# A change to a kernel

A Trainium2 kernel in raw Bass. Each change is traced through the code before it is run; then its result is given, and at the end why.

## The inputs

From the reference program:

~~~python
D_MODEL = 1024
BATCH = 1
SEQ = 512
DEPTH = 1
ATTN_GROUPS = ((128, 1), (512, 4), (2048, 16))
ATTN_HEADS_PER_GROUP = 8
ATTN_HEAD_DIM = 64
ATTN_BLOCK = 128
N_ATTN_HEADS = len(ATTN_GROUPS) * ATTN_HEADS_PER_GROUP
ATTN_QKV_WIDTH = 3 * N_ATTN_HEADS * ATTN_HEAD_DIM
ATTN_OUT = ATTN_HEADS_PER_GROUP * ATTN_HEAD_DIM
GLA_HEADS = 4
GLA_DK = D_MODEL // 2
GLA_DV = D_MODEL
GLA_HK = GLA_DK // GLA_HEADS
GLA_HV = GLA_DV // GLA_HEADS
GLA_GATE_RANK = 16
GLA_TAU = 16.0
GLA_CHUNK = 64
D_FF = 4 * D_MODEL
N_BRANCHES = 2
EPS = 1e-6
_IN_SIZES = (ATTN_QKV_WIDTH, GLA_DK, GLA_DK, GLA_DV, GLA_DV, GLA_GATE_RANK, N_BRANCHES * D_MODEL)
D_IN = sum(_IN_SIZES)
_IN_OFFSETS = tuple(int(v) for v in np.cumsum(_IN_SIZES)[:-1])
DEPTH_2 = 2
HEAD_DIM = 64
A_Q_HEADS = 8
A_KV_HEADS = 2
A_GROUP = A_Q_HEADS // A_KV_HEADS
A_WINDOW = 128
A_BLOCK = 128
B_HEADS = 8
GRID_W = 64
NA_KH = 8
NA_KW = 16
RET_HEADS = 8
RET_DK = D_MODEL // RET_HEADS
RET_DV = 2 * D_MODEL // RET_HEADS
def setup_inputs(seed=0):
    out = dict(first_inputs(seed))
    for name, value in second_inputs(seed + 1).items():
        if name != "x":
            out[name + "_2"] = value
    return out
def setup_inputs(seed=0):
    import zlib
    import numpy as np
    out = dict(_drawn_inputs(seed))
    spreads = {}
    factors = {'norm1_g': 2.944,
     'attn_q_norm_g': 8.0,
     'attn_k_norm_g': 8.0,
     'gla_gate_bias': 3.038,
     'gla_out_norm_g': 6.776,
     'branch_gate_bias': 3.499,
     'norm2_g': 2.709,
     'attn_norm_e_2': 8.0,
     'q_norm_a_2': 8.0,
     'k_norm_a_2': 8.0,
     'sink_a_2': 4.782,
     'q_norm_b_2': 8.0,
     'k_norm_b_2': 8.0,
     'rpb_b_2': 38.458,
     'ret_norm_o_2': 4.055,
     'ret_gn_o_2': 27.605,
     'mlp_norm_2': 2.72}
    for name, (base, spread) in spreads.items():
        noise = np.random.default_rng([zlib.crc32(name.encode()), seed]).standard_normal(out[name].shape)
        drawn = base * np.exp(spread * noise) if base else spread * noise
        out[name] = __import__('jax').numpy.asarray(drawn.astype(out[name].dtype))
    for name, factor in factors.items():
        out[name] = (out[name] * factor).astype(out[name].dtype)
    return out
~~~

## The kernel

This version passes the check below. Parts that the changes do not touch are left out, as marked.

~~~python
from contextlib import ExitStack
import concourse.bass as bass
from concourse import mybir
F32 = mybir.dt.float32
F32R = mybir.dt.float32r
ALU = mybir.AluOpType
ACT = mybir.ActivationFunctionType
AX = mybir.AxisListType
P = 128
SEQ = 512
D = 1024
KD = D // P
NT = SEQ // P
# ... lines 14 to 18 left out
E = 64
QKV = 3 * 24 * E
# ... lines 21 to 41 left out
def plan():
# ... lines 43 to 58 left out
    def ff(i, w1, w2, row):
        steps[f"ff{i}"] = len(units)
        for f in range(FB):
            for j in range(KD):
                units.append(("up", w1, row, f * D + P * j, KD, j))
# ... lines 64 to 80 left out
        s = 4 * p
        out = [[("att", "dil", s, 1)], [("att", "dil", s, 0)], [("att", "dil", s, 2), ("att", "dil", s, 3)]]
        for i in range(s + 1, s + 4):
            out += [[("att", "dil", i, 0), ("att", "dil", i, 1)], [("att", "dil", i, 2), ("att", "dil", i, 3)]]
        return out
    todo = [(s, [("mask",)] if i == 1 else None) for i, s in enumerate(three(0))]
    for p in range(1, 4):
        todo += zip(three(p), dilated(p - 1))
    q = dilated(3)
    todo += zip(gates(0), [q[0] + q[1]] + q[2:])
    todo += [(("copy", w, 0, PA, KD, ("pa", 0)), [("att", "dil", 16, 1)])]
    gla = [[[("gla", h, i), ("gla", h, i + 1)] for i in range(0, 12, 2)] for h in range(4)]
    for h in range(1, 4):
        gla[h][0] = [("gla", h, 0), ("gla", h - 1, 12), ("gla", h, 1), ("gla", h - 1, 13)]
        gla[h][1].append(("gla", h - 1, 14))
        gla[h - 1][5].insert(1, ("gla", h, -1))
    gla[3] += [[("gla", 3, 12), ("gla", 3, 13)], [("gla", 3, 14)]]
    todo += zip([("branch", "w_attn_branch", 0, P * j, 4, (0, j)) for j in range(KD)],
                [("pa",), None, ("lg", 0), ("lg", 1), None, ("lg", 2), None, ("lg", 3)])
    todo += zip(gla_head(0), [("sums", i) for i in range(4)] + [None, ("gla", 0, -1)])
    for h in range(1, 4):
        todo += zip(gla_head(h), gla[h - 1])
    todo += zip(gates(1), gla[3])
    todo += [(("branch", "w_gla_branch", 0, P * j, KD, (1, j)), None) for j in range(KD)]
    todo += [(("mix", "w_out", 0, P * j, KD, j), None) for j in range(KD)]
    pipeline("l1", todo)
    ff(0, "w_ff_up", "w_ff_down", 0)
    w = "w_in_e_2"
    def pair(p):
        return [("head", w, 0, QB + P * p, KD, ("b", "q", p)), ("head", w, 0, KB + P * p, KD, ("b", "k", p)),
                ("turn", w, 0, VB + P * p, KD, ("b", p))]
    def w_out_e(half):
        return [("down", "w_out_e_2", 512 * half, P * j, 4, j) for j in range(KD)]
    specs = [("head", w, 0, QA + P * i, KD, ("a", "q", i)) for i in range(4)]
    specs[1:1] = [("head", w, 0, KA, KD, ("a", "k", 0)), ("turn", w, 0, VA, KD, ("a", 0))]
    todo = [(specs[0], None), (specs[1], ("bias",)), (specs[2], None)]
    even = [("att", "even", i) for i in range(32 + 3)]
    ends = [0, 1, 3, 5, 7, 9, 11, 13, 15, 16, 19, 21, 23, 24, 26, 28]
    todo += [(s, even[ends[i]:ends[i + 1]]) for i, s in enumerate(specs[3:] + pair(0) + pair(1) + pair(2) + pair(3))]
    todo += beside(w_out_e(0), even[28:])
    todo += [(s, None) for s in w_out_e(1)]
    pipeline("l2", todo)
    ff(1, "w_mlp_in_2", "w_mlp_out_2", 0)
    def head(h):
        w = "w_in_o_2"
        return ([("copy", w, 0, P * h, KD, ("q", h)), ("copy", w, 0, D + P * h, KD, ("k", h))]
                + [("turn", w, 0, 2 * D + 2 * P * h + P * i, KD, (h, i)) for i in range(2)]
                + [("silu", w, 0, 4 * D + 2 * P * h + P * i, KD, (h, i)) for i in range(2)])
    ret = [[("ret", h, i) for i in range(6)] for h in range(HEADS)]
    todo = list(zip(head(0), [None] + [("rates", i) for i in range(4)] + [None]))
    for h in range(1, 5):
        todo += zip(head(h), ret[h - 1])
    todo += zip([("down", "w_out_o_2", 0, P * j, KD, j) for j in range(KD)], ret[4][:4] + [None] * 4)
    todo += zip(head(5), ret[4][4:] + [None] * 4)
    todo += zip(head(6), ret[5])
# ... lines 136 to 142 stand in the diff
    return units, steps
def build(nc, a, out, units, steps):
    with ExitStack() as ctx:
        def sb(name, shape, dt=F32):
            return ctx.enter_context(nc.sbuf_tensor(name, shape, dt))
        def sem(name):
            return ctx.enter_context(nc.semaphore(name))
        x = sb("x", [P, KD, SEQ])
        raw = sb("raw", [P, 4, KD, P])
        whi = sb("whi", [P, 4, KD, P], F32R)
        wlo = sb("wlo", [P, 4, KD, P], F32R)
        hhi = sb("hhi", [P, KD, SEQ], F32R)
        hlo = sb("hlo", [P, KD, SEQ], F32R)
        uhi = sb("uhi", [P, KD, SEQ], F32R)
        ulo = sb("ulo", [P, KD, SEQ], F32R)
        stage = sb("stage", [P, 2, SEQ])
        tmp = sb("tmp", [P, 2, SEQ])
        ident = sb("ident", [P, P])
        ones = sb("ones", [P, P])
        bones = sb("bones", [P, P], F32R)
        ones_r = sb("ones_r", [P, P], F32R)
        vec = sb("vec", [P, VALL])
        const = sb("const", [P, 4])
        rstd = sb("rstd", [P, SEQ])[:, :]
        nbias = sb("nbias", [P, 16])
        arena = sb("arena", [P, 17000])
        squares = stage[:, 0, :]
        bones_in = arena[:, 16800:16800 + P]
        psum = ctx.enter_context(nc.psum_tensor("psum", [P, 8, 512], F32))
        MB = psum[:, 7, :]
        eps = const[:, 0:1]
        def gain(name, k, tiles=0):
            c = VEC[name][0] + k
            return vec[:, c:c + 1]
        raw_in = [sem(f"raw_in{i}") for i in range(4)]
        hi_done, lo_done = sem("hi_done"), sem("lo_done")
        unit_done, evacuated, posted = sem("unit_done"), sem("evacuated"), sem("posted")
        x_in, vec_in = [sem(f"x_in{i}") for i in range(KD)], sem("vec_in")
        const_done, vec_ready = sem("const_done"), sem("vec_ready")
        dve_step, act_step = sem("dve_step"), sem("act_step")
        norm_sq, norm_sum, norm_total, norm_rstd = sem("norm_sq"), sem("norm_sum"), sem("norm_total"), sem("norm_rstd")
        norm_hi, norm_lo = sem("norm_hi"), sem("norm_lo")
        head_sq, up_hi, gate_abs = sem("head_sq"), sem("up_hi"), sem("gate_abs")
        head_low, bones_ready = sem("head_low"), sem("bones_ready")
        gate_ln, gate_log, gate_exp = sem("gate_ln"), sem("gate_log"), sem("gate_exp")
        out_done = sem("out_done")
        NORMS = [("l1", "norm1_g", 0), ("ff0", "norm2_g", 0), ("l2", "attn_norm_e_2", 0), ("ff1", "mlp_norm_2", 0),
                 ("l3", "ret_norm_o_2", 0), ("ff2", "mlp_norm_2", KD)]
        ORDER = {n[0]: i for i, n in enumerate(NORMS)}
        def first(name):
            return steps[name] if name.startswith("ff") else steps[name][0][0]
        shared = [u for u, s in enumerate(units) if s[0] in ("turn", "head")]
        shared_before = {u: shared[i - 1] if i else None for i, u in enumerate(shared)}
        CONSTS = 8
        HALVINGS = (64, 32, 16, 8, 4, 2, 1)
        ARENA = 17000
        UNIT_OF = {s[:4]: u for u, s in enumerate(units)}
        XB = psum[:, 6, :]
# ... lines 201 to 256 left out
        updates = [psum[:, 2, 0:256], psum[:, 3, 0:256], MB[:, 0:256]]
# ... lines 258 to 286 left out
        att_hi, att_lo, att_part = sem("att_hi"), sem("att_lo"), sem("att_part")
        items = []
# ... lines 289 to 292 left out
        pa_parts, up_parts = uhi[:, 4, :], uhi[:, 5, :]
        parts_zero, pa_hi, up_hi_w, parts_ready = sem("parts_zero"), sem("pa_hi"), sem("up_hi_w"), sem("parts_ready")
        def square_sum(operand, h):
            hi, lo = operand
            return hi[:, 2 * (h % 4), :], lo[:, 2 * (h % 4), :]
        WHOLE = 4
        RETU = {h: i for i, h in enumerate(h for h in range(HEADS) if h != WHOLE)}
        SPLIT_NORMS = {n: i for i, n in enumerate(ORDER[s] for s in ("ff0", "l2", "ff1", "l3", "ff2"))}
        norm_sum_hi, norm_sum_lo = sem("norm_sum_hi"), sem("norm_sum_lo")
        HALF = [slice(0, 64), slice(64, P)]
        run_at["dil"] = len(items)
        for p in range(HEADS // 2):
            buf = p % 2
            for n in range(NT):
                lo = max(n - 1, 0)
                w0, w1 = (n + 1 - lo) * P, 32 * (n + 1)
                items.append(dict(run="dil", kind="dil", p=p, n=n, lo=lo, w0=w0, w1=w1, width=w0 + 2 * w1, at=0,
                                  q=d_q[buf].rearrange("p g (j l) -> p g j l", j=4), k=d_k[buf],
                                  v=d_v[buf].rearrange("p t (g c) -> p t g c", g=GROUPS),
                                  unit=UNIT_OF["turn", "w_in", 0, 4096 + P * p]))
        def windowed(p):
            for n in range(NT):
                lo, hi = max(n - 1, 0), min(n + 2, NT)
                kv = p // 2
                items.append(dict(
                    run="even", kind="win", p=p, n=n, width=(hi - lo) * P, at=0, q=e_q[:, p, P * n:P * n + P],
                    k=[(e_k if kv == i else e_k2)[HALF[i], P * lo:P * hi] for i in range(2)],
                    bias=win_bias[:, :, P * (lo - n + 1):P * (hi - n + 1)],
                    blocks=[(slice(0, P), [e_v[:, b, E * kv:E * kv + E]] * 2) for b in range(lo, hi)],
                    unit=max(UNIT_OF["turn", "w_in_e_2", 0, VA], UNIT_OF["head", "w_in_e_2", 0, QA + P * p])))
        def neighbours(p):
            for n in range(NT):
                lo, hi = max(P * n - 64, 0), min(P * n + 192, SEQ)
                bias = near_first if n == 0 else near_last if n == NT - 1 else near_bias
                rows = [slice(64, P) if n == 0 else slice(0, P), slice(0, 64) if n == NT - 1 else slice(0, P)]
                v = n_v[p % 2]
                items.append(dict(
                    run="even", kind="near", p=p, n=n, width=hi - lo, at=64 if n == 0 else 0,
                    q=n_q[p % 2][:, P * n:P * n + P], k=[n_k[p % 2][HALF[i], lo:hi] for i in range(2)],
                    bias=bias[:, 2 * p:2 * p + 2, :],
                    blocks=[(rows[b], [v[rows[b], (n + b) % NT, E * i:E * i + E] for i in range(2)]) for b in range(2)],
                    unit=UNIT_OF["turn", "w_in_e_2", 0, VB + P * p]))
        run_at["even"] = len(items)
        for what, p in ((windowed, 0), (windowed, 1), (windowed, 2), (neighbours, 0), (neighbours, 1), (windowed, 3),
                        (neighbours, 2), (neighbours, 3)):
            what(p)
        run_n = {r: sum(it["run"] == r for it in items) for r in run_at}
        for it in items:
            it["ps"], it["pts"] = (e_p, e_pt) if it["run"] != "dil" else (d_p, d_pt)
        def done_items(kind, pairs):
            return max(i for i, it in enumerate(items) if it["kind"] == kind and it["p"] < pairs) + 1
        def probabilities(g):
            it = items[g]
            p = it["ps"][g % len(it["ps"])]
            return p[:, :, it["at"]:it["at"] + it["width"]]
# ... lines 348 to 355 stand in the diff
            if it["kind"] == "dil":
                return (operand[:, p, P * n:P * n + P].rearrange("p (i j) -> p j i", j=4),
                        src.rearrange("p (j i) -> p j i", j=4))
            o = operand[:, 4 + p, :].rearrange("p (r c) -> p c r", r=8)[:, 16 * n:16 * n + 16, :]
            return o, src.rearrange("p (c r) -> p c r", r=8)
        GL = 8
        TURNS = {u: i for i, u in enumerate(u for u, s in enumerate(units) if s[0] == "turn")}
        HEADU = {u: i for i, u in enumerate(u for u, s in enumerate(units) if s[0] == "head")}
        GATES = ("silu", "sigmoid")
        GATEU = {u: i for i, u in enumerate(u for u, s in enumerate(units) if s[0] in GATES)}
        EVACU = {u: i for i, u in enumerate(u for u, s in enumerate(units) if s[0] in ("turn", "head", "up") + GATES)}
        UPU = {u: i for i, u in enumerate(u for u, s in enumerate(units) if s[0] == "up")}
        OPENING = 5
        def bank(u):
            return psum[:, 5 if u == 2 else u % 2, :]
        def put_off(prev, u):
            if prev is None:
                return False
            gate = units[prev][0] in GATES and not (units[u][0] == "copy" and units[u][5][0] == "gq")
            return gate or prev in HEADU
        first_operand, second_operand = (hhi, hlo), (uhi, ulo)
        def normed(n):
            return first_operand if n == 0 else second_operand
        def head_squares(u):
            hi, lo = first_operand if units[u][5][0] in ("a", "b") else second_operand
            return hi[:, KD - 1, :], lo[:, KD - 1, :]
        block = ctx.enter_context(nc.Block())
        @block.sync
        def _(sp):
            def load(u, more=0, block=None):
                kt = units[u][4]
                if u >= 4:
                    sp.wait_ge(hi_done, u - 3 + more)
                    sp.wait_ge(lo_done, u - 3 + more)
                src = a["packed"][u] if block is None else a["packed"][bass.ds(block, 1)].rearrange("a p c -> (a p) c")
                sp.dma_start(raw[:, u % 4, 0:kt, :], src[:, 0:kt * P].rearrange("p (k c) -> p k c", k=kt))\
                  .then_inc(raw_in[u % 4], 16)
            def static(name):
                for u, _, _ in steps[name]:
                    if u is not None and u >= 4:
                        load(u)
            def ff(i):
                with sp.Fori(0, FB) as f:
                    for j in range(16):
                        load(steps[f"ff{i}"] + j, f * 16, steps[f"ff{i}"] + j + f * 16)
            load(0)
            for k in range(KD):
                sp.dma_start(x[:, k, :], a["xt"][:, k, :]).then_inc(x_in[k], 16)
            for u in range(1, 4):
                load(u)
            for name, _, _ in NORMS:
                if name.startswith("ff"):
                    ff(int(name[2]))
                else:
# ... lines 410 to 415 left out
        def _(pool):
# ... lines 417 to 449 left out
            def normalise(run):
                for g in range(run_at[run], run_at[run] + run_n[run]):
                    p, c = probabilities(g), cols[:, g % 4, :]
                    pool.wait_ge(att_part, g + 1)
                    part = c[:, 6:8].rearrange("p (i k) -> p i k", k=1).to_broadcast([P, 2, items[g]["width"]])
# ... lines 455 to 471 left out
            pool.wait_ge(att_lo, done_items("dil", 4))
# ... lines 473 to 478 left out
            def within(out, src, w0, low):
                n = out.shape[2] // 8
                for h in range(HEADS):
                    o, i = [v[:, h, :].rearrange("p (w r) -> p w r", r=8) for v in (out, src)]
# ... lines 483 to 517 left out
        def _(act):
# ... lines 519 to 551 left out
            def square_head(u):
                act.wait_ge(evacuated, EVACU[u] + 1)
                if u in HEADU and 0 < u < OPENING - 1:
                    act.wait_ge(head_sum, HEADU[u])
                nc.scalar.activation(head_squares(u)[0], stage[:, u % 2, :], ACT.Square).then_inc(head_sq, 1)
# ... lines 557 to 560 left out
            def ret(h, part):
# ... lines 562 to 580 left out
                if part == 4:
                    act.wait_ge(ret_var, h + 1)
                    nc.scalar.activation(r_rstd, MB, ACT.Ln, bias=const[:, 1:2], scale=1.0 / (2 * P)).then_inc(act_step, 1)
# ... lines 584 to 603 left out
            def copy_turned(g):
                it, pt = items[g], turned_p(g)
# ... lines 606 to 608 left out
                if it["kind"] == "dil" and it["w1"] < P:
                    w0, w1 = it["w0"], it["w1"]
                    nc.scalar.copy(pt[:, :, 0:w0], psum[:, 4:6, 0:w0])
                    nc.scalar.copy(pt[0:w1, :, 256:512], psum[0:w1, 4:6, 256:512]).then_inc(att_copy, 1)
                else:
                    w = {"dil": SEQ, "near": 256, "win": it["width"]}[it["kind"]]
                    nc.scalar.copy(pt[:, :, 0:w], psum[:, 4:6, 0:w]).then_inc(att_copy, 1)
            def exponentials(g):
                it, p, c = items[g], probabilities(g), cols[:, g % 4, :]
# ... lines 618 to 625 left out
            def head_hi(g):
                act.wait_ge(att_pv, g + 1)
                o, src = head_out(g, (second_operand if items[g]["kind"] == "dil" else first_operand)[0])
                nc.scalar.copy(o, src).then_inc(att_hi, 1)
            def att(run, s, k=None):
                at, count = run_at[run], run_n[run]
                if run == "dil":
# ... lines 633 to 638 left out
                    if k == 1 and s == count:
                        act.wait_ge(att_lo, at + count)
# ... lines 641 to 667 left out
            def gla(h, part):
# ... lines 669 to 690 left out
                if part == 12:
# ... lines 692 to 694 left out
                    nc.scalar.activation(g_rstd, MB, ACT.Ln, bias=eps, scale=1.0 / (2 * P)).then_inc(act_step, 1)
# ... lines 696 to 707 left out
            def static(name):
# ... lines 709 to 715 left out
                for u, prev, parts in steps[name][OPENING if name == "l1" else 0:]:
                    if prev in HEADU and not put_off(prev, u):
                        square_head(prev)
# ... lines 719 to 731 left out
                    if head and name == "l2":
                        square_head(prev)
# ... lines 734 to 742 left out
                    if head and name == "l1":
                        square_head(prev)
# ... lines 745 to 764 left out
            def norm(n):
# ... lines 766 to 769 left out
                nc.scalar.activation(rstd, MB, ACT.Ln, bias=eps, scale=1.0 / D).then_inc(act_step, 1)
                act.wait_ge(act_step, chain.up())
                nc.scalar.activation(rstd, rstd, ACT.Exp, scale=-0.5).then_inc(norm_rstd, 1)
            def opening():
# ... lines 774 to 780 left out
                square_head(0)
                split_hi(4)
                continue_with(0)
                square_head(1)
                split_hi(5)
                square_head(2)
# ... lines 787 to 789 left out
                square_head(3)
# ... lines 791 to 834 left out
        def _(dve):
# ... lines 836 to 868 left out
            def square_head(u):
                s, t = stage[:, u % 2, :], tmp[:, u % 2, :]
                hi, lo = head_squares(u)
                dve.wait_ge(evacuated, EVACU[u] + 1)
                if u in HEADU and 0 < u < OPENING - 1:
                    dve.wait_ge(head_sum, HEADU[u])
                dve.tensor_tensor(t, s, s, ALU.mult).then_inc(dve_step, 1)
                dve.wait_ge(dve_step, chain.up())
                dve.wait_ge(head_sq, HEADU[u] + 1)
                dve.tensor_tensor(lo, t, hi.bitcast(F32), ALU.subtract).then_inc(head_low, 1)
            def post(u, f=0):
# ... lines 880 to 898 left out
                if kind == "sigmoid":
                    branch, i = j
                    if branch == 0 and i == 0:
                        dve.wait_ge(att_lo, done_items("dil", 3))
# ... lines 903 to 919 left out
                if kind == "turn":
                    if j[0] == "a":
                        o = e_v
                    elif j[0] == "b":
                        o = n_v[j[1] % 2]
                        if j[1] >= 2:
                            dve.wait_ge(att_lo, done_items("near", j[1] - 1))
# ... lines 927 to 951 left out
                if kind == "head":
# ... lines 953 to 955 left out
                    if layer == "d":
                        o = (d_q if which == "q" else d_k)[i % 2][:, j[3], :]
                        if i >= 2:
                            dve.wait_ge(att_lo, done_items("dil", i - 1))
                    if layer == "a":
                        o = e_q[:, i, :] if which == "q" else e_k
                    if layer == "b":
                        o = (n_q if which == "q" else n_k)[i % 2]
                        if i >= 2:
                            dve.wait_ge(att_lo, done_items("near", i - 1))
# ... lines 966 to 1017 left out
            def ret(h, part):
# ... lines 1019 to 1031 left out
                if part == 1:
                    updates = [psum[:, b, 2 * P * i:2 * P * i + 2 * P] for b in (2, 3, 7) for i in range(2)]
                    for n, (which, src, old) in enumerate(((0, 0, None), (1, 1, 0), (3, 2, None), (4, 3, 3), (2, 4, 1), (5, 5, 4))):
# ... lines 1035 to 1037 left out
                        if old is None:
                            dve.tensor_copy(new, updates[src]).then_inc(ret_state, 1)
                        else:
                            c = 16 + h + (8 if which > 2 else 0)
                            dve.wait_ge(ret_state, 6 * h + n)
                            dve.scalar_tensor_tensor(out=new, in0=r_s[:, old, :], scalar=r_z[:, c:c + 1], in1=updates[src],
# ... lines 1044 to 1067 left out
            def softmax(g):
                it, p, c = items[g], probabilities(g), cols[:, g % 4, :]
# ... lines 1070 to 1083 left out
                if it["kind"] == "dil":
                    w0, w1 = it["w0"], it["w1"]
                    own = d_bias[:, 256 - w0:256].rearrange("p (i k) -> p i k", i=1).to_broadcast([P, 2, w0])
                    dve.tensor_tensor(p[:, :, 0:w0], psum[:, 2:4, 0:w0], own, ALU.add)
                    o, src = [v.rearrange("p i (g l) -> p i g l", g=2) for v in
                              (p[:, :, w0:w0 + 2 * w1], psum[:, 2:4, w0:w0 + 2 * w1])]
                    later = d_bias[:, 256:512].rearrange("p (i g l) -> p i g l", i=1, g=2)[:, :, :, P - w1:P]
                    ins = dve.tensor_tensor(o, src, later.to_broadcast([P, 2, 2, w1]), ALU.add)
# ... lines 1092 to 1102 left out
            def normalise(g):
                it, p, c = items[g], probabilities(g), cols[:, g % 4, :]
# ... lines 1105 to 1111 left out
            def head_lo(g):
                dve.wait_ge(att_hi, g + 1)
                hi, lo = second_operand if items[g]["kind"] == "dil" else first_operand
                o, src = head_out(g, lo)
                top, _ = head_out(g, hi)
                dve.tensor_tensor(o, src, top.bitcast(F32), ALU.subtract).then_inc(att_lo, 1)
# ... lines 1118 to 1132 left out
            def ahead(prev, part):
                return (prev is not None and part[:2] == ("att", "even") and part[2] < run_n["even"]
                        and items[run_at["even"] + part[2]]["unit"] < prev)
# ... lines 1136 to 1157 left out
            def gla(h, part):
# ... lines 1159 to 1215 left out
                if part == 9:
                    dve.wait_ge(gl_level, GL * h + 8)
                    dve.wait_ge(g_mask_ready, 1)
                    for bank, lo, hi in ((4, 0, 4), (5, 4, 6)):
                        src = psum[:, bank, 0:P * (hi - lo)].rearrange("p (i c t) -> p i c t", c=NT, t=32)
                        m = g_mask[:, lo:hi, :].rearrange("p i (c t) -> p i c t", c=1).to_broadcast([P, hi - lo, NT, 32])
                        ins = dve.tensor_tensor(g_small[:, lo:hi, :].rearrange("p i (c t) -> p i c t", c=NT), src, m, ALU.mult)
                    ins.then_inc(dve_step, 1)
                    dve.wait_ge(dve_step, chain.up())
                    for step in (3, 1, 1):
                        if step == 3:
                            dve.tensor_tensor(g_small[:, 0:3, :], g_small[:, 0:3, :], g_small[:, 3:6, :], ALU.add)\
                               .then_inc(dve_step, 1)
                            src = 1
                        else:
                            dve.tensor_tensor(g_small[:, 0, :], g_small[:, 0, :], g_small[:, src, :], ALU.add)\
                               .then_inc(dve_step, 1)
                            src += 1
# ... lines 1234 to 1273 left out
            def static(name):
# ... lines 1275 to 1278 left out
                for u, prev, parts in steps[name][OPENING if name == "l1" else 0:]:
# ... lines 1280 to 1293 left out
                    if prev in HEADU and not head:
                        square_head(prev)
# ... lines 1296 to 1315 left out
                    if head and name == "l2":
                        square_head(prev)
# ... lines 1318 to 1321 left out
                    for part in parts if not soon else []:
                        PARTS[part[0]](*part[1:])
                    if late and pending is None:
                        post(prev)
                    if head and name == "l1":
                        square_head(prev)
            def normed_lo(n, k):
                _, name, k0 = NORMS[n]
                hi, lo = normed(n)
                dve.wait_ge(norm_hi, KD * n + k + 1)
                dve.scalar_tensor_tensor(out=lo[:, k, :], in0=x[:, k, :], scalar=gain(name, k0 + k),
                                         in1=hi[:, k, :].bitcast(F32), op0=ALU.mult,
                                         op1=ALU.subtract).then_inc(norm_lo, 1)
            def norm_low(n):
                if n in SPLIT_NORMS:
                    hi, lo = first_operand
                    dve.wait_ge(norm_sum_hi, SPLIT_NORMS[n] + 1)
                    dve.tensor_tensor(lo[:, KD - 1, :], squares, hi[:, KD - 1, :].bitcast(F32), ALU.subtract)\
                       .then_inc(norm_sum_lo, 1)
            def add_squares(n, k):
                dve.wait_ge(norm_sq, KD * n + k + 1)
                if k == 0:
                    dve.tensor_copy(squares, tmp[:, 0, :]).then_inc(norm_sum, 1)
                else:
                    dve.wait_ge(norm_sum, KD * n + k)
                    dve.tensor_tensor(squares, squares, tmp[:, k % 2, :], ALU.add).then_inc(norm_sum, 1)
            def squares_after(n, k):
                if n < len(NORMS) and k >= 1:
                    normed_lo(n, k - 1)
                    if k == KD - 1:
                        normed_lo(n, k)
                    if n in POOL_NORMS:
                        return
                    add_squares(n, k - 1)
                    if k == KD - 1:
                        add_squares(n, k)
            def opening():
                split_lo(1)
                for k in range(KD):
                    if k == 4:
                        split_lo(2)
                    add_squares(0, k)
                mask()
                split_lo(3)
                dve.wait_ge(norm_rstd, 1)
                evacuate(0)
                square_head(0)
                evacuate(1)
                split_lo(4)
                post(0)
                square_head(1)
                evacuate(2)
                square_head(2)
                post(1)
# ... lines 1376 to 1383 stand in the diff
                        norm_low(n)
                        dve.wait_ge(norm_rstd, n + 1)
                    if j:
                        evacuate(b + j - 1, f)
                    if j < 16 and not (following == len(NORMS) and j >= 14):
                        split_lo(b + j + 2, f * 16)
                    if j:
                        post(b + j - 1, f)
                        if following is not None:
                            squares_after(following, j - 9)
            def ff(i):
                b, n = steps[f"ff{i}"], ORDER[f"ff{i}"]
                ff_block(b, 0, n)
                with dve.Fori(0, FB - 2) as f:
                    ff_block(b + 16, f, None)
                ff_block(b, FB - 1, None, n + 1)
            dve.wait_ge(const_done, CONSTS)
            dve.wait_ge(vec_in, 16)
            b0 = VEC["branch_gate_bias"][0]
            dve.tensor_scalar(nbias[:, :], vec[:, b0:b0 + 16], -1.0, None, ALU.mult).then_inc(vec_ready, 1)
            dve.tensor_copy(bones[:, :], bones_in).then_inc(bones_ready, 1)
            dve.tensor_copy(ones_r[:, :], ones[:, :]).then_inc(bones_ready, 1)
            q_norms = vec[:, VROWS:VROWS + 6].rearrange("p (a b) -> p a b", b=2)[:, :, 0]
            dve.tensor_scalar(q_norms, q_norms, E ** -0.5, None, ALU.mult).then_inc(dve_step, 1)
            dve.wait_ge(dve_step, chain.up())
            for k in range(KD):
                if k == 1:
                    split_lo(0)
                normed_lo(0, k)
            for n, (name, _, _) in enumerate(NORMS):
                if name.startswith("ff"):
                    ff(int(name[2]))
                else:
                    static(name)
        @block.tensor
        def _(pe):
            mix0, gla_branch0 = UNIT_OF["mix", "w_out", 0, 0], UNIT_OF["branch", "w_gla_branch", 0, 0]
            heads_before = {UNIT_OF["branch", "w_attn_branch", 0, 0]: "dil", UNIT_OF["down", "w_out_e_2", 0, 0]: "win",
                            UNIT_OF["down", "w_out_e_2", 512, 0]: "near"}
            outputs_before = {UNIT_OF["down", "w_out_o_2", 0, 0]: 0, UNIT_OF["down", "w_out_o_2", D, 0]: 8,
                              UNIT_OF["down", "w_out_o_2", D + 4 * P, 0]: 12}
            norm_before = {first(n[0]): i for i, n in enumerate(NORMS)}
            def products(u, n0, n1, hi, lo, more=0):
                kt = units[u][4]
                g = bank(u)
                for n in range(n0, n1):
                    k, part = divmod(n, 3)
                    if u in norm_before and part == 0:
                        pe.wait_ge(norm_lo, KD * norm_before[u] + k + 1)
                    if u in heads_before and part == 0:
                        pe.wait_ge(att_lo, done_items(heads_before[u], k + 1))
                    if u in outputs_before and part == 0:
                        pe.wait_ge(ret_out, outputs_before[u] + k + 1)
                    if u == gla_branch0 and part == 0:
# ... lines 1438 to 1441 left out
                    mm = pe.matmul(g, w[:, u % 4, k, :], v[:, k, :], start=n == 0, stop=n == 3 * kt - 1)
                if n1 == 3 * kt:
                    mm.then_inc(unit_done, 1)
# ... lines 1445 to 1451 left out
            def shared_bank(u):
# ... lines 1453 to 1458 left out
                if units[u][0] == "turn":
# ... lines 1460 to 1462 left out
                    for t in range(NT):
                        src = classes[:, t, :] if by_class else stage[:, u % 2, P * t:P * t + P]
                        mm = pe.transpose(XB[:, P * t:P * t + P], src, ident[:, :])
                    mm.then_inc(turned, 1)
# ... lines 1467 to 1474 left out
            def ret(h, part):
                q, k, v = r_q[h % 2], r_k[h % 2], r_v[h % 2]
                if part == 0:
# ... lines 1478 to 1480 left out
                    for c in range(NT):
                        t = slice(P * c, P * c + P)
                        mm = pe.matmul(psum[:, 2, t], k[:, t], q[:, t], start=True, stop=True)
                    mm.then_inc(ret_qk, 1)
                    for c in range(NT):
                        mm = pe.transpose(psum[:, 3, P * c:P * c + P], k[:, P * c:P * c + P], ident[:, :])
                    mm.then_inc(ret_kt, 1)
                if part == 1:
# ... lines 1489 to 1494 left out
                    for b, pair in ((2, ((r_kf, 0), (r_kf, 1))), (3, ((r_kb, 3), (r_kb, 2))), (7, ((r_kf, 2), (r_kb, 1)))):
                        for i, (kz, c) in enumerate(pair):
                            mm = pe.matmul(psum[:, b, 2 * P * i:2 * P * i + 2 * P], kz[:, c if kz is r_kf else c - 1, :], v[:, c, :],
                                           start=True, stop=True)
                        mm.then_inc(ret_upd, 1)
# ... lines 1500 to 1505 left out
                if part == 2:
# ... lines 1507 to 1511 left out
                    for n in range(3):
                        for i in range(2):
                            mm = pe.matmul(psum[:, 4 + i, P * n:P * n + P], r_s[:, 5 - n, P * i:P * i + P], r_qb[:, n, :],
                                           start=False, stop=n == 2)
                    mm.then_inc(ret_pv, 1)
                if part == 4:
                    if h == WHOLE:
                        pe.wait_ge(ret_total, h + 1)
                        pe.matmul(MB, ones[:, :], r_sq[:, 0, :], start=True, stop=True).then_inc(ret_var, 1)
                        return
                    hi, lo = square_sum(first_operand, h)
                    pe.wait_ge(ret_sq_lo, RETU[h] + 1)
                    pe.matmul(MB, ones_r[:, :], hi, start=True, stop=False)
                    pe.matmul(MB, ones_r[:, :], lo, start=False, stop=True).then_inc(ret_var, 1)
            def scores(g):
                it = items[g]
                pe.wait_ge(posted, it["unit"] + 1)
                if g == run_at[it["run"]]:
                    if g:
                        pe.wait_ge(att_lo, g)
                    else:
                        pe.wait_ge(mask_copied, 1)
                else:
                    pe.wait_ge(att_sm, g)
                if it["kind"] == "dil":
                    n, w0, w1 = it["n"], it["w0"], it["w1"]
                    for j in range(4):
                        for i, r in enumerate(HALF):
                            pe.matmul(psum[32 * j:32 * j + 32, 2 + i, 0:w0], it["q"][r, 0, j, 32 * n:32 * n + 32],
                                      it["k"][r, 0, P * it["lo"]:P * it["lo"] + w0], start=True, stop=True)
                    for c in range(2):
                        for j in range(4):
                            for i, r in enumerate(HALF):
                                mm = pe.matmul(psum[32 * j:32 * j + 32, 2 + i, w0 + w1 * c:w0 + w1 * c + w1],
                                               it["q"][r, 1 + c, j, 32 * n:32 * n + 32], it["k"][r, 1 + c, P * j:P * j + w1],
                                               start=True, stop=True)
                else:
                    for i, r in enumerate(HALF):
                        mm = pe.matmul(psum[:, 2 + i, 0:it["width"]], it["q"][r], it["k"][i], start=True, stop=True)
                mm.then_inc(att_qk, 1)
            def turn(g):
                it = items[g]
                p = it["ps"][g % len(it["ps"])]
                pe.wait_ge(att_norm, g + 1)
                if g:
                    pe.wait_ge(att_copy, g)
                for i in range(2):
                    if it["kind"] == "near":
                        pe.transpose(psum[:, 4 + i, 0:P], p[:, i, 0:P], ident[:, :])
                        n = it["at"] + it["width"] - P
                        mm = pe.transpose(psum[0:n, 4 + i, P:2 * P], p[:, i, P:P + n], ident[:, :])
                        continue
                    w0 = it["w0"] if it["kind"] == "dil" else it["width"]
                    for b in range(w0 // P):
                        mm = pe.transpose(psum[:, 4 + i, P * b:P * b + P], p[:, i, P * b:P * b + P], ident[:, :])
                    if it["kind"] == "dil":
                        w1 = it["w1"]
                        for c in range(2):
                            mm = pe.transpose(psum[0:w1, 4 + i, 256 + P * c:256 + P * c + P],
                                              p[:, i, w0 + w1 * c:w0 + w1 * c + w1], ident[:, :])
                mm.then_inc(att_t, 1)
# ... lines 1573 to 1597 stand in the diff
                at, count = run_at[run], run_n[run]
                if run == "dil":
                    if k == 0:
                        scores(at + s)
                    if k == 1 and s:
                        use(at + s - 1)
                    if k == 3:
                        turn(at + s)
                    return
                if s < count:
                    scores(at + s)
                if 0 <= s - 3 < count:
                    use(at + s - 3)
                if 0 <= s - 2 < count:
                    turn(at + s - 2)
            def mask():
                pe.wait_ge(pick_ready, 1)
                pe.matmul(psum[:, 2, 0:P], d_pick[0:4, :], d_pick[0:4, :], start=True, stop=True).then_inc(mask_sums, 1)
            def lg(t):
                if t == 0:
                    pe.wait_ge(parts_ready, 2)
                    pe.wait_ge(att_lo, done_items("dil", 4))
                pe.matmul(psum[:, 2 + t, :], up_parts[0:81, P * t:P * t + P], pa_parts[0:81, :], start=True, stop=True).then_inc(lg_pe, 1)
            def gla(h, part):
                q, k, v, r = g_head[h % 2]
                def level(n):
                    if n < 7:
                        pe.wait_ge(gl_f, 9 * h + n + 1)
                        ke = qe = g_z[n % 4]
                    else:
                        ke, qe = k, q
                    if n == 0:
                        for c in range(NT):
                            mm = pe.matmul(psum[0:64, 3, 64 * c:64 * c + 64], ke[:, P * c:P * c + 64],
                                           qe[:, P * c + 64:P * c + P], start=True, stop=True)
                    elif n == 1:
                        for c in range(NT):
                            for j in range(2):
                                o = P * c + 64 * j
                                mm = pe.matmul(psum[64 * j:64 * j + 32, 3, 256 + 32 * c:288 + 32 * c], ke[:, o:o + 32],
                                               qe[:, o + 32:o + 64], start=True, stop=True)
                    else:
                        i = n - 2
                        for c in range(NT):
                            for j in range(4):
                                o = P * c + 32 * j
                                at_ = P * (i % 4) + 32 * c
                                mm = pe.matmul(psum[32 * j:32 * j + 32, 4 + i // 4, at_:at_ + 32], ke[:, o:o + 32],
                                               qe[:, o:o + 32], start=True, stop=True)
                    mm.then_inc(gl_level, 1)
                if part == 2:
                    pe.wait_ge(posted, UNIT_OF["turn", "w_in", 0, VG + 2 * P * h + P] + 1)
                    if h:
                        pe.wait_ge(gl_kt, h)
                        pe.wait_ge(gl_state, 3 * h)
# ... lines 1653 to 1658 left out
                if part == 9:
                    pe.wait_ge(gl_f, 9 * h + 9)
                    pe.wait_ge(gl_a, 2 * h + 1)
                    for c in range(NT):
                        mm = pe.transpose(psum[:, 3, P * c:P * c + P], g_kb[:, P * c:P * c + P], ident[:, :])
                    mm.then_inc(gl_kt_pe, 1)
                if part == 10:
# ... lines 1666 to 1671 left out
                    for c in range(NT):
                        for i in range(2):
                            mm = pe.matmul(psum[:, 4 + i, P * c:P * c + P], v[:, c, P * i:P * i + P], g_a[:, c, :],
                                           start=c == 0, stop=False)
                    for c in range(1, NT):
                        pe.wait_ge(gl_state, 3 * h + c)
                        for i in range(2):
                            mm = pe.matmul(psum[:, 4 + i, P * c:P * c + P], g_states[c][:, P * i:P * i + P],
                                           g_qb[:, P * c:P * c + P], start=False, stop=c == NT - 1)
                    mm.then_inc(gl_pv, 1)
                if part == 12:
                    hi, lo = square_sum(second_operand, h)
                    pe.wait_ge(gl_sq_lo, h + 1)
                    pe.matmul(MB, ones_r[:, :], hi, start=True, stop=False)
                    pe.matmul(MB, ones_r[:, :], lo, start=False, stop=True).then_inc(gl_sum, 1)
# ... lines 1687 to 1756 left out
            def norm(n):
                if n in SPLIT_NORMS:
                    pe.wait_ge(norm_sum_lo, SPLIT_NORMS[n] + 1)
                    pe.matmul(MB, ones_r[:, :], first_operand[0][:, KD - 1, :], start=True, stop=False)
                    pe.matmul(MB, ones_r[:, :], first_operand[1][:, KD - 1, :], start=False, stop=True).then_inc(norm_total, 1)
                    return
                pe.wait_ge(norm_sum, KD * (n + 1))
                pe.matmul(MB, ones[:, :], squares, start=True, stop=True).then_inc(norm_total, 1)
# ... lines 1765 to 1785 left out
def kernel(**inputs):
# ... lines 1787 to 1790 left out
    data = {n: _np.asarray(v) for n, v in inputs.items()}
# ... lines 1792 to 1798 left out
    laid_out = {n: v for n, v in data.items() if n not in WEIGHTS and n not in VEC and n not in HEADVEC and n != "x"}
# ... lines 1800 to 1810 left out
    for name, value in laid_out.items():
# ... lines 1812 to 1818 left out
~~~

## The check

Each version is built for the chip and then run in the instruction-level simulator with its race detector on. The run must end, and the outputs must be finite and agree with the reference within bounds. A version can fail by a data race, a semaphore race, a deadlock, NaN or inf, wrong values, a read of memory that it has not written, or a refusal by the build. The simulator fills memory that was never written with NaN and refuses most reads of bytes that still belong to an earlier tile. The race detector takes semaphore waits and drains, with what follows from them, as order. Queue order serves between TensorE's matmuls and transposes, except in the row-tile case below; on another engine it does not order a compute instruction's write after an earlier compute instruction's read, whatever the distance. It also counts as data races, when nothing orders them, two engines on one PSUM bank and 32-partition quadrant, reads included; two matmuls from different row tiles of one tiling mode into one bank and quadrant; and two Pool instructions in which different Q7 cores both read or both write the same 16 partitions, the cores being counted from each operand's start partition. A wait on an engine's compute instruction covers its earlier compute instructions. Most reads of SBUF or PSUM bytes last written under another tensor's name are refused, padding included.

## Change 1, to the kernel above

~~~diff
--- before.py
+++ after.py
@@ -136,7 +136,7 @@
     todo += zip(head(7), ret[6])
     r = ret[7]
     todo += zip([("down", "w_out_o_2", D, P * j, 4, j) for j in range(KD)],
-                [r[0], None, r[1], [r[2], r[3]], r[4], None, r[5], None])
+                [None, r[0], None, r[1], [r[2], r[3]], r[4], None, r[5]])
     todo += [(("down", "w_out_o_2", D + 4 * P, P * j, 4, j), None) for j in range(KD)]
     pipeline("l3", todo)
     ff(2, "w_mlp_in_2", "w_mlp_out_2", D)
@@ -348,8 +348,10 @@
         def turned_p(g):
             it = items[g]
             return it["pts"][g % len(it["pts"])]
+        def item_sum(g):
+            return MB[:, P * (g % 2):P * (g % 2) + P]
         def head_out(g, operand):
-            it, src = items[g], MB[:, 0:P]
+            it, src = items[g], item_sum(g)
             p, n = it["p"], it["n"]
             if it["kind"] == "win":
                 return operand[:, p, P * n:P * n + P], src
@@ -1376,8 +1378,8 @@
                 split_lo(5)
                 evacuate(3)
                 post(2)
+                square_head(3)
                 split_lo(6)
-                square_head(3)
             def ff_block(b, f, n, following=None):
                 for j in range(17):
                     if j == 1 and n is not None:
@@ -1573,25 +1575,26 @@
             def use(g):
                 it, pt = items[g], turned_p(g)
                 pe.wait_ge(att_copy, g + 1)
-                if g:
-                    pe.wait_ge(att_lo, g)
+                if g >= 2:
+                    pe.wait_ge(att_lo, g - 1)
+                out_ = item_sum(g)
                 if it["kind"] == "dil":
                     lo, w0, w1, v = it["lo"], it["w0"], it["w1"], it["v"]
                     for b in range(w0 // P):
                         for i, r in enumerate(HALF):
-                            pe.matmul(MB[r, 0:P], v[:, lo + b, 0, E * i:E * i + E], pt[:, i, P * b:P * b + P],
+                            pe.matmul(out_[r, :], v[:, lo + b, 0, E * i:E * i + E], pt[:, i, P * b:P * b + P],
                                       start=b == 0, stop=False)
                     for c in range(2):
                         for j in range(4):
                             o = 256 + P * c + 32 * j
                             for i, r in enumerate(HALF):
-                                mm = pe.matmul(MB[r, 32 * j:32 * j + 32], v[0:w1, j, 1 + c, E * i:E * i + E],
+                                mm = pe.matmul(out_[r, 32 * j:32 * j + 32], v[0:w1, j, 1 + c, E * i:E * i + E],
                                                pt[0:w1, i, o:o + 32], start=False, stop=c == 1 and j == 3)
                 else:
                     blocks = it["blocks"]
                     for b, (rows, v) in enumerate(blocks):
                         for i, r in enumerate(HALF):
-                            mm = pe.matmul(MB[r, 0:P], v[i], pt[rows, i, P * b:P * b + P],
+                            mm = pe.matmul(out_[r, :], v[i], pt[rows, i, P * b:P * b + P],
                                            start=b == 0, stop=b == len(blocks) - 1)
                 mm.then_inc(att_pv, 1)
             def att(run, s, k=None):
~~~

### Trace

**Step 1. Hunks in order.**
- Hunk 1, `plan()`: the list for `r = ret[7]` beside the eight `("down", "w_out_o_2", D, ...)` units moves each part one unit later. It touches the schedule of PSUM banks 2 to 5 and 7 in `ret`, and the `ret_*` semaphores.
- Hunk 2: new `item_sum(g)`, `MB[:, P * (g % 2):P * (g % 2) + P]`. `head_out` takes its source from it. `MB` is `psum[:, 7, :]`.
- Hunk 3, DVE `opening()`: `square_head(3)` moves in front of `split_lo(6)`. It touches `stage`, `tmp`, `head_low`, `lo_done`.
- Hunk 4, PE `use(g)`: the wait goes from `att_lo >= g` (for g of 1 or more) to `att_lo >= g - 1` (for g of 2 or more). The outputs go to `out_`, the half chosen by the parity of g.

**Step 2. Hunk 1: are all parts still run, and in time?**
The old list had r[0] at unit 0, r[1] at 2, r[2] and r[3] at 3, r[4] at 4, r[5] at 6. The new one has them at 1, 3, 4, 5 and 7. The length is eight in both, so `zip` drops nothing. The consumer is `outputs_before`: `D + 4 * P` maps to 12, so its k = 0 product waits `ret_out >= 13` and k = 3 waits 16, which are heads 6 and 7. The units at row D wait for 9 to 12, which are heads 4 and 5 and independent of r. Part 5 of head 7 now goes with the last row-D unit, ahead of the first unit that needs it. Its DVE body is in left-out lines, but in plan order it still precedes its consumer. The printed lines show no cycle.

**Step 3. Hunk 3: can `square_head(3)` wait on something behind `split_lo(6)`?**
Its waits, apart from the `dve_step` wait for its own product, are `evacuated >= EVACU[3] + 1`, posted by `evacuate(3)` three lines before; `head_sum >= HEADU[3]`, if unit 3 is a head; and `head_sq >= HEADU[3] + 1`, from ACT's `square_head(3)`. ACT prints `square_head(2)`, then three left-out lines, then `square_head(3)`. ACT's square waits on `evacuated` and `head_sum`, neither of which comes from `split_lo(6)`. A cycle would need PE to run unit 6 before the sum of an earlier head; PE's opening is left out. `split_lo(6)` and `square_head(3)` name different buffers (`wlo` against `stage`, `tmp`, `head_squares`). Nothing printed fails here.

**Step 4. Hunk 2: are the shapes and bytes right?**
For g = 0 the columns are 0:128, for g = 1 they are 128:256, for g = 15 they are 128:256. Each half is 512 bytes per partition inside the 2 KiB bank 7. `out_[r, :]` is 64 by 128, as `MB[r, 0:P]` was; `out_[r, 32 * j:32 * j + 32]` stays inside it. `head_out`'s rearrangements apply to a 128-wide slice as before. Both readers, ACT `head_hi` and DVE `head_lo`, take `src` from `head_out`, so writer and readers agree on the half.

**Step 5. Does `start` in one half harm the other half?**
The Trainium skill's PSUM page says that a first matmul clears the written bits over the whole 2 KiB bank in the quadrants that it writes, and leaves the data alone. Item g's group is closed before item g + 1's starts, since both are issued in order on PE. So the clear at `start=b == 0` touches bits that no open accumulation needs, and item g - 1's data survives. The two row halves r are separate quadrants. Values hold.

**Step 6. Hunk 4: what separates item g's matmuls from item g - 1's readers?**
Item 0: `use(0)` writes bank 7, columns 0:128, and increments `att_pv` to 1. ACT `head_hi(0)` waits `att_pv >= 1` and reads that bank, posting `att_hi` 1. DVE `head_lo(0)` waits `att_hi >= 1`, reads the bank, and posts `att_lo` 1.
Item 1: `use(1)` waits `att_copy >= 2` and, with g = 1, no `att_lo` at all. It writes bank 7, columns 128:256, partitions 0 to 127. Formerly `att_lo >= 1` covered `head_lo(0)`.
Item 2 waits `att_lo >= 1`, which covers the readers of item 0 only; that wait does not cover item 1's readers. In the middle, item 20 waits 19, so the readers of item 19 (whose `att_lo` reaches 20) are not covered.
The columns are disjoint, but the bank and all four quadrants are the same. The skill's PSUM page counts disjoint columns of one bank and quadrant as a collision between a TensorE write and a ScalarE or VectorE read. The check counts it as a data race.

**Step 7. Could another wait supply the lost order?**
In the "even" run PE's step s issues `scores(s)`, `use(s - 3)`, `turn(s - 2)`. `scores(s)` waits `att_sm >= g`, the softmax of the item before. That covers `head_lo(s - 4)` only if DVE issues it ahead of `softmax(s - 1)`; the DVE body of `att` is left out.
The tail lacks even that path. With 32 items, s = 34 has no scores, and `use` takes item 31 of the run. Its other wait is `att_copy`, from ACT `copy_turned` of item 31, which hangs on PE's `turn` of item 31, which waits `att_norm` for item 31. A Pool routine `normalise(run)` waits `att_part`; a DVE `normalise(g)` exists too, and which serves which run is left out. If Pool serves this run, `att_part` comes from the exponential side of item 31, and the read of item 30 by `head_lo` is not an ancestor of it on printed lines. If DVE serves it, its place against `head_lo` decides.
In the "dil" run, `use(s - 1)` at k = 1 follows `scores(s)` at k = 0 and `turn(s - 1)` at k = 3 of the previous step. `head_lo(s - 2)` cannot run until `use(s - 2)`, at k = 1 of that step, is done, while `softmax(s - 1)` can start after k = 0. A DVE order that takes the softmax first leaves `head_lo(s - 2)` uncovered by `att_sm`.

**Step 8. ACT's read, likewise.**
`head_hi(g - 1)` is covered by `att_copy >= g + 1` only if ACT issues it before `copy_turned(g)`; that order is left out. DVE's read is the weaker one, having only `att_lo` as its own release.

**Step 9. Weighing.**
Hunks 1 to 3 close on printed lines, apart from orders that are left out. Hunk 4 drops the wait in `use(g)` that keeps PE's write to bank 7 behind the DVE read of the preceding item, and splitting by columns does not separate a bank. The uncertainty is whether hidden engine order still implies the wait. The forecast is a PSUM bank conflict in the attention items between `use(g)` and `head_lo(g - 1)`, with values likely to be right otherwise.

Verdict before the run: it fails with a data race (chance of passing: 17 in 100).

### Result

The version failed with a data race.

~~~text
PsumBankConflict: PSUM bank conflict (core 0): DVE READ(psum) and the earlier PE WRITE(psum) both use PSUM bank 7, partitions 0-31, and nothing orders them: the earlier instruction is PE instruction #5519 and engine DVE is only synchronized with PE instructions through #5500.
Prior Instruction I-14275 :  PE Matmult out=[dt.float32@psum_set+3712:[[4096, 64], [1, 128]]] in=[dt.float32@arena_set+16256:[[17000, 128], [1, 128]], dt.float32@arena_set+3328:[[17000, 128], [1, 64]]] start_tensor_calc=False stop_tensor_calc=True tile_size=(128, 64) tile_position=(0, 0) 
Current Instruction I-6757 : DVE TensorTensor wait:S[att_hi]>=17 out=[dt.float32r@hlo_set:[[4096, 128], [1, 128]]] in=[dt.float32@psum_set+3584:[[4096, 128], [1, 128]], dt.float32@hhi_set:[[4096, 128], [1, 128]]] op=AluOpType.subtract  update:S[att_lo]++1
~~~

## Why change 1 failed

Another version passed the same check. Against the failing version:

~~~diff
--- before.py
+++ after.py
@@ -348,10 +348,8 @@
         def turned_p(g):
             it = items[g]
             return it["pts"][g % len(it["pts"])]
-        def item_sum(g):
-            return MB[:, P * (g % 2):P * (g % 2) + P]
         def head_out(g, operand):
-            it, src = items[g], item_sum(g)
+            it, src = items[g], MB[:, 0:P]
             p, n = it["p"], it["n"]
             if it["kind"] == "win":
                 return operand[:, p, P * n:P * n + P], src
@@ -1575,26 +1573,25 @@
             def use(g):
                 it, pt = items[g], turned_p(g)
                 pe.wait_ge(att_copy, g + 1)
-                if g >= 2:
-                    pe.wait_ge(att_lo, g - 1)
-                out_ = item_sum(g)
+                if g:
+                    pe.wait_ge(att_lo, g)
                 if it["kind"] == "dil":
                     lo, w0, w1, v = it["lo"], it["w0"], it["w1"], it["v"]
                     for b in range(w0 // P):
                         for i, r in enumerate(HALF):
-                            pe.matmul(out_[r, :], v[:, lo + b, 0, E * i:E * i + E], pt[:, i, P * b:P * b + P],
+                            pe.matmul(MB[r, 0:P], v[:, lo + b, 0, E * i:E * i + E], pt[:, i, P * b:P * b + P],
                                       start=b == 0, stop=False)
                     for c in range(2):
                         for j in range(4):
                             o = 256 + P * c + 32 * j
                             for i, r in enumerate(HALF):
-                                mm = pe.matmul(out_[r, 32 * j:32 * j + 32], v[0:w1, j, 1 + c, E * i:E * i + E],
+                                mm = pe.matmul(MB[r, 32 * j:32 * j + 32], v[0:w1, j, 1 + c, E * i:E * i + E],
                                                pt[0:w1, i, o:o + 32], start=False, stop=c == 1 and j == 3)
                 else:
                     blocks = it["blocks"]
                     for b, (rows, v) in enumerate(blocks):
                         for i, r in enumerate(HALF):
-                            mm = pe.matmul(out_[r, :], v[i], pt[rows, i, P * b:P * b + P],
+                            mm = pe.matmul(MB[r, 0:P], v[i], pt[rows, i, P * b:P * b + P],
                                            start=b == 0, stop=b == len(blocks) - 1)
                 mm.then_inc(att_pv, 1)
             def att(run, s, k=None):
~~~

The message comes from `use(17)` meeting `head_lo(16)`. The DVE instruction waits `att_hi` >= 17, so it is `head_lo(16)`, the first "even" item after 16 "dil" items. It reads psum+3584 = 7 * 512, which is bank 7, column 0. The PE write is at +3712, 128 columns further: the odd half from `item_sum`, so most likely item 17, whose last block has `start` false and `stop` true.

`pe.wait_ge(att_lo, g - 1)` makes `use(17)` wait only for 16, which `head_lo(15)` supplies. Its other wait, `att_copy` >= 18, does not bring in `head_lo(16)`. The detector finds DVE synchronized with PE only through #5500, and the write is #5519.

The deciding rule is in the check and on the PSUM page: two engines on one bank and 32-partition quadrant conflict, disjoint columns included. The repair's `if g: pe.wait_ge(att_lo, g)` makes `use(17)` wait for 17, hence for `head_lo(16)`; that is a cure. The return to `MB[:, 0:P]` goes with it, but by itself would leave the accesses unordered.

A chip would be harmed when the accesses overlap: the PSUM page reports an error and wrong read data for TensorE writes against VectorE reads (this kernel not run there).

The trace in hindsight. Step 6 decided it: dropped wait, same bank and quadrants, disjoint columns no defence. The reported pair, likely 17 against 16, fits its rule.

Step 7 is false in "`use(s - 1)` at k = 1 follows `scores(s)` at k = 0": `dilated` lists `("att", "dil", s, 1)` before `("att", "dil", s, 0)` for s = 4p, so at s = 4, 8, 12 `use` comes first, and at s = 16 only k = 1 is listed. Step 3 miscounts: after the change `evacuate(3)` stands two lines before `square_head(3)`, not three; nothing rests on it.

Steps 7 and 8 left DVE and ACT order open because DVE's `att` body and most of ACT's are left out; the message settles that DVE's read is unordered at the first even items, not just in the tail. Steps 2 and 3 rested partly on left-out lines; the passing version keeps both reorderings.

To carry over. When a PSUM accumulator is double-buffered by columns and the release wait is loosened by one item, check whether both halves lie in one bank and quadrant; if so, the previous item's readers must still be ordered before the next write.
